# A change to a kernel

A Trainium2 kernel in raw Bass. Each change is traced through the code before it is run; then its result is given, and at the end why.

## The inputs

From the reference program:

~~~python
D_MODEL = 1024
BATCH = 1
SEQ = 512
DEPTH = 1
DEC_BATCH = 1
DEC_SEQ = 1024
PAST_LEN = 128
GRID_W = 64
N_Q_HEADS = 16
N_KV_HEADS = 4
HEAD_DIM = 64
Q_BLOCK = 128
ROPE_THETA = 10000.0
AXIS_DIM = HEAD_DIM // 2
Q_WIDTH = N_Q_HEADS * HEAD_DIM
KV_WIDTH = N_KV_HEADS * HEAD_DIM
SSM_WIDTH = 512
SSM_GROUP = 16
N_SSM_GROUPS = SSM_WIDTH // SSM_GROUP
SSM_STATE = 64
N_DIRECTIONS = 2
STEP_MIN = 1e-3
STEP_MAX = 1e-1
D_FF = 4 * D_MODEL
EPS = 1e-6
IN_WIDTH = Q_WIDTH + 2 * KV_WIDTH + SSM_WIDTH + 2 * D_MODEL
SPLIT_POINTS = (
    Q_WIDTH,
    Q_WIDTH + KV_WIDTH,
    Q_WIDTH + 2 * KV_WIDTH,
    Q_WIDTH + 2 * KV_WIDTH + SSM_WIDTH,
    Q_WIDTH + 2 * KV_WIDTH + SSM_WIDTH + D_MODEL,
)
kernel_name = "hybrid_gated_s5_axial_gqa_encoder"
_drawn_inputs = setup_inputs
def setup_inputs(seed: int = 0) -> dict:
    key = jax.random.key(seed)
    ks = jax.random.split(key, 24)
    f32 = jnp.float32
    def normal(k, shape, scale):
        return jax.random.normal(k, shape, f32) * scale
    n_idx = jnp.arange(SSM_STATE, dtype=f32)
    lam_shape = (DEPTH, N_DIRECTIONS, N_SSM_GROUPS, SSM_STATE)
    return {
        "x_prompt": jax.random.normal(ks[0], (BATCH, SEQ, D_MODEL), f32),
        "x_sample": jax.random.normal(ks[1], (DEC_BATCH, DEC_SEQ, D_MODEL), f32),
        "norm_mix": 1.0 + normal(ks[2], (DEPTH, D_MODEL), 0.02),
        "w_in": normal(ks[3], (DEPTH, D_MODEL, IN_WIDTH), D_MODEL ** -0.5),
        "q_norm": 1.0 + normal(ks[4], (DEPTH, HEAD_DIM), 0.02),
        "k_norm": 1.0 + normal(ks[5], (DEPTH, HEAD_DIM), 0.02),
        "w_attn_proj": normal(ks[6], (DEPTH, Q_WIDTH, D_MODEL), Q_WIDTH ** -0.5),
        "ssm_lambda_re": -0.5 + normal(ks[7], lam_shape, 0.01),
        "ssm_lambda_im": math.pi * n_idx + normal(ks[8], lam_shape, 0.01),
        "ssm_log_step": jax.random.uniform(ks[9], (DEPTH, N_DIRECTIONS, N_SSM_GROUPS), f32,
                                           math.log(STEP_MIN), math.log(STEP_MAX)),
        "ssm_b_re": normal(ks[10], (DEPTH, N_DIRECTIONS, N_SSM_GROUPS, SSM_STATE, SSM_GROUP), SSM_GROUP ** -0.5),
        "ssm_b_im": normal(ks[11], (DEPTH, N_DIRECTIONS, N_SSM_GROUPS, SSM_STATE, SSM_GROUP), SSM_GROUP ** -0.5),
        "ssm_c_re": normal(ks[12], (DEPTH, N_DIRECTIONS, N_SSM_GROUPS, SSM_GROUP, SSM_STATE), SSM_STATE ** -0.5),
        "ssm_c_im": normal(ks[13], (DEPTH, N_DIRECTIONS, N_SSM_GROUPS, SSM_GROUP, SSM_STATE), SSM_STATE ** -0.5),
        "ssm_d": normal(ks[14], (DEPTH, SSM_WIDTH), 1.0),
        "w_glu_a": normal(ks[15], (DEPTH, SSM_WIDTH, D_MODEL), SSM_WIDTH ** -0.5),
        "w_glu_b": normal(ks[16], (DEPTH, SSM_WIDTH, D_MODEL), SSM_WIDTH ** -0.5),
        "w_out": normal(ks[17], (DEPTH, D_MODEL, D_MODEL), D_MODEL ** -0.5),
        "norm_mlp": 1.0 + normal(ks[18], (DEPTH, D_MODEL), 0.02),
        "w_ff1": normal(ks[19], (DEPTH, D_MODEL, D_FF), D_MODEL ** -0.5),
        "w_ff2": normal(ks[20], (DEPTH, D_FF, D_MODEL), D_FF ** -0.5),
    }
def setup_inputs(seed=0):
    import zlib
    import numpy as np
    out = dict(_drawn_inputs(seed))
    spreads = {}
    factors = {'norm_mix': 8.0, 'q_norm': 8.0, 'k_norm': 8.0, 'ssm_lambda_re': 8.0, 'norm_mlp': 3.251}
    for name, (base, spread) in spreads.items():
        noise = np.random.default_rng([zlib.crc32(name.encode()), seed]).standard_normal(out[name].shape)
        drawn = base * np.exp(spread * noise) if base else spread * noise
        out[name] = __import__('jax').numpy.asarray(drawn.astype(out[name].dtype))
    for name, factor in factors.items():
        out[name] = (out[name] * factor).astype(out[name].dtype)
    return out
~~~

## The kernel

This version passes the check below. Parts that the changes do not touch are left out, as marked.

~~~python
import math
from contextlib import ExitStack
import numpy as np
import concourse.bass as bass
from concourse import mybir
ALU = mybir.AluOpType
ACT = mybir.ActivationFunctionType
AX = mybir.AxisListType
F32 = mybir.dt.float32
F32R = mybir.dt.float32r
P = 128
D_MODEL = 1024
D_FF = 4096
HEAD = 64
NQ, NKV = 16, 4
LEN_A, LEN_B = 512, 1024
TOK = LEN_A + LEN_B
BLK = 512
NBLK = TOK // BLK
KD = D_MODEL // P
# ... lines 21 to 24 left out
GROUPS, GC, STATE = 32, 16, 64
LN_EXP = "natural_log_exp_and_others"
Q_T, K_T, V_T, U_T, GA_T, GS_T = 0, 8, 10, 12, 16, 24
PROJ_T = 32
def f32(ap):
    return ap.bitcast(F32)
# ... lines 31 to 37 left out
QK_T = V_T
CH_A, CH_B = LEN_A // CHUNK, LEN_B // CHUNK
NCH = CH_A + CH_B
BATCH = 4
# ... lines 42 to 48 left out
        sem = lambda name: ctx.enter_context(nc.semaphore(name))
        self.u_v = [sem(f"stored_u_v{s}") for s in range(2)]
        self.gates = [sem(f"stored_gates{c}") for c in range(NBLK)]
        self.y = sem("stored_y")
        self.turn = sem("turn")
        self.attention = [sem(f"stored_attention{s}") for s in range(2)]
        self.stage = [ctx.enter_context(nc.sbuf_tensor(f"stage{s}", [P, TOK], F32)) for s in range(2)]
# ... lines 56 to 58 left out
        sb = lambda name, shape, dt=F32: ctx.enter_context(nc.sbuf_tensor(name, shape, dt))
        sem = lambda name: ctx.enter_context(nc.semaphore(name))
# ... lines 61 to 68 left out
        first, second = f32(self.k1[:, 0, LEN_A:TOK]), f32(block[2])
# ... lines 70 to 78 left out
        self.ones_set = sem("a_ones_set")
        self.max_mm = sem("a_max_mm")
        self.max_found = sem("a_max_found")
        self.y_ready = sem("s_y_ready")
# ... lines 83 to 112 left out
class Ahead:
    N_MIX = 6
    def __init__(self, nc, ctx, mid):
        sb = lambda name, shape, dt=F32: ctx.enter_context(nc.sbuf_tensor(name, shape, dt))
        sem = lambda name: ctx.enter_context(nc.semaphore(name))
        self.v = [sb(f"a_va{i}", [P, LEN_A // P, NKV, P], F32R) for i in range(2)]
        self.y_hi, self.y_lo = (t[:].rearrange("p k h d -> p k (h d)") for t in self.v)
        halves = lambda b: [b[:, i * KD * BLK:(i + 1) * KD * BLK].rearrange("p (k n) -> p k n", k=KD) for i in range(2)]
        self.a_hi, self.a_lo = halves(mid.block[0]), halves(mid.block[1])
        self.h_hi, self.h_lo = halves(mid.block[2])
# ... lines 123 to 128 stand in the diff
        self.mixlo_ready = sem("t_mixlo_ready")
        self.whi_ready = sem("t_whi_ready")
        self.wlo_ready = sem("t_wlo_ready")
# ... lines 132 to 135 left out
    def load_w(self, sp, w_tail, j):
        sp.dma_start(self.w_raw[j][:], w_tail[j]).then_inc(self.w_in_s[j], 16)
# ... lines 138 to 152 left out
def store_outputs(sp, mix_y, y, b_groups, done, chunk_toks=range(CHUNK)):
# ... lines 154 to 160 left out
        sb = lambda name, shape, dt=F32: ctx.enter_context(nc.sbuf_tensor(name, shape, dt))
        self.x_hi, self.x_lo, self.ident = mid.x_hi, mid.x_lo, mid.ident
        self.rs = sb("x_rs", [P, TOK])
        self.w_raw = [sb(f"w_raw{s}", [P, KD, P]) for s in range(2)]
        self.w_hi = [sb(f"w_hi{s}", [P, KD, P], F32R) for s in range(2)]
        self.w_lo = [sb(f"w_lo{s}", [P, KD, P], F32R) for s in range(2)]
# ... lines 167 to 182 left out
def project(nc, st, sh, x_t, w_in, gain, ones_d, qk_gain, head_mean_d, tables_d, lam_d, step_d, b_d, c_d, d_d,
            sign_d, ident_d, proj, roped):
    with ExitStack() as ctx:
        sb = lambda name, shape, dt=F32: ctx.enter_context(nc.sbuf_tensor(name, shape, dt))
        sem = lambda name: ctx.enter_context(nc.semaphore(name))
        x_hi, x_lo, rs, w_raw, w_hi, w_lo, stage = sh.x_hi, sh.x_lo, sh.rs, sh.w_raw, sh.w_hi, sh.w_lo, st.stage
        sq = sb("p1_sq", [P, 2, BLK])
# ... lines 190 to 219 left out
        acc = ctx.enter_context(nc.psum_tensor("p1_acc", [P, 6, BLK], F32))
# ... lines 221 to 225 left out
        w_in_s = [sem(f"p1_w_in{s}") for s in range(2)]
# ... lines 227 to 231 left out
        ln_done = sem("p1_ln_done")
# ... lines 233 to 235 left out
        whi_ready = sem("p1_whi_ready")
        wlo_ready = sem("p1_wlo_ready")
        summed = sem("p1_summed")
        evicted = sem("p1_evicted")
# ... lines 240 to 262 left out
        QK_PAIRS = QK_T // 2
        PAIRS_ = GA_T // 2
        NQK = NBLK * QK_T
        cols = lambda b: slice(b * BLK, (b + 1) * BLK)
        def all_pairs(eng, pair):
            pair(0, False, True)
            pair(1, True, True)
# ... lines 270 to 277 stand in the diff
        def means_due(i, r):
            if is_first(i):
                return (0, 1) if r == 5 else ()
            if isinstance(i, int) and i == 1 and r < 2:
                return (2 * r - 4, 2 * r - 3)
            return (r - MEAN_LAG,)
        ACT_SQ = 5
# ... lines 285 to 291 left out
        with nc.Block() as block:
            @block.sync
            def _(sp):
                def load_w(m, s):
                    sp.dma_start(w_raw[s][:], w_in[m]).then_inc(w_in_s[s], 16)
# ... lines 297 to 332 left out
                def pair(i, behind, own):
                    for r in range(6):
# ... lines 335 to 344 left out
                        if has(i, k, behind, own):
                            sp.wait_ge(lo_ready, 6 * i + (k + 1))
                            rows, tok = place(i, k)
# ... lines 348 to 354 stand in the diff
                for s in range(2):
                    sp.wait_ge(hi_out[s], 16 * (NQK // 2))
# ... lines 357 to 362 stand in the diff
                act.sem_inc(hln_done, 1)
                act.wait_ge(gain_in, 16)
                act.wait_ge(eps_set, 2)
                def high(s, count):
                    act.wait_ge(w_in_s[s], count)
                    act.activation(w_hi[s][:], w_raw[s][:], ACT.Copy).then_inc(whi_ready, 1)
                def split(b, k):
                    act.wait_ge(x_in[b][k // 2], 16 if b < 2 else 32)
                    act.activation(x_hi[b][:, k], x_tile(b, k), ACT.Identity,
                                   scale=g[:, k:k + 1]).then_inc(xhi_ready, 1)
# ... lines 373 to 400 left out
                def pair(i, behind, own):
                    first = is_first(i)
                    if behind and not own:
                        act.wait_ge(angle_ready, 1)
                        act.activation(mag[:], z[:, 0], ACT.Exp).then_inc(polar_ready, 1)
                        act.activation(sh.ratio[:], z[:, 0], ACT.Exp, scale=float(CHUNK)).then_inc(polar_ready, 1)
                        act.activation(unit[:, 0, 1], ang[:, 0], ACT.Sin).then_inc(polar_ready, 1)
# ... lines 408 to 414 stand in the diff
                            act.wait_ge(evicted, 6 * i + (6 + r + 1))
                            if not first or r >= 2:
                                act.wait_ge(hmean_ready, 6 * i + (r - 1))
                            act.activation(sq[:, r % 2], stage[r // 3][:, cols(r % 3)],
                                           ACT.Square).then_inc(hsq_ready, 1)
                        k = r - MEAN_LAG
                        if has(i, k, behind, own):
# ... lines 422 to 427 left out
                            act.activation(head_rs[:, k % 2], head_rs[:, k % 2], ACT.Exp,
                                           scale=-0.5).then_inc(hrs_ready, 1)
# ... lines 430 to 537 left out
            def _(dve):
# ... lines 539 to 592 left out
                def pair(i, behind, own, kinds=(0, 0)):
                    first = is_first(i)
                    for r in range(6):
# ... lines 596 to 601 left out
                        dve.tensor_tensor(stage[s][:, cols(b)], acc[:, r], rs[:, cols(b)],
                                          ALU.mult).then_inc(evicted, 1)
# ... lines 604 to 606 left out
                        if has(i, k, behind, own):
                            rope(i, k, kinds[int(k >= 0)])
                        if has(i, k - 1, behind, own):
# ... lines 610 to 616 stand in the diff
                    def link(ins):
                        n_link[0] += 1
# ... lines 619 to 637 left out
                pair(1, True, True)
                with dve.Fori(2, K_T // 2) as i:
# ... lines 640 to 646 stand in the diff
                def x_means(b):
                    if b == 0:
                        pe.wait_ge(ones_in, 16)
                    if b == 2:
                        pe.wait_ge(ln_done, 2)
# ... lines 652 to 689 left out
def gates_and_states(nc, st, sh, mid, ps, w_in, proj, mix, roped):
    with ExitStack() as ctx:
        sb = lambda name, shape, dt=F32: ctx.enter_context(nc.sbuf_tensor(name, shape, dt))
        sem = lambda name: ctx.enter_context(nc.semaphore(name))
        N = BATCH * NCH
        W = BATCH * 8 * GC
        R_OUT = 32 + GC
        w_raw, w_hi, w_lo = sh.w_raw, sh.w_hi, sh.w_lo
        gate = sb("s_gate", [P, 2, BLK])
# ... lines 699 to 722 left out
        S_BANK, Y_BANK, G_BANK = 0, 4, 6
# ... lines 724 to 739 left out
        y_done = sem("s_y_done")
        y_ready = mid.y_ready
        w_in_s = [sem(f"g_w_in{s}") for s in range(2)]
        whi_ready = sem("g_whi_ready")
        wlo_ready = sem("g_wlo_ready")
        summed = sem("g_summed")
        evicted = sem("g_evicted")
        stored = st.gates
        BATCHES = GROUPS // BATCH
# ... lines 749 to 751 left out
        class Batch:
            def __init__(self, i, o):
                self.i, self.o, self.par = i, o, o % 2
            def times(self, m, c):
                return self.o * m + c if self.i is None else self.i * (2 * m) + (self.o * m + c)
            def next(self):
                return Batch(self.i, self.o + 1)
# ... lines 759 to 766 left out
        with nc.Block() as block:
            @block.sync
            def _(sp):
# ... lines 770 to 776 left out
                                         ).then_inc(u_in[b.par], 16)
# ... lines 778 to 783 stand in the diff
                for s in range(2):
                    sp.wait_ge(st.u_v[s], 16 * (GA_T - QK_T) // 2)
                load_u(Batch(None, 0))
                def batch(b, first, last):
                    def store_gate(r):
# ... lines 789 to 803 stand in the diff
                                     resp[:, :, 7 - s:15 - s].rearrange("p g l c -> p g (l c)")
                                     ).then_inc(local_in, 16)
                    store_gate(3)
                    if not last:
                        sp.wait_ge(y_out, b.times(PER_U, 16))
# ... lines 809 to 824 left out
                mid.place_max(sp, 1, 1)
# ... lines 826 to 835 stand in the diff
                                   ps[:, Y_BANK:Y_BANK + 2, 0:2 * NCH].rearrange("p b (g k) -> p b g k", g=2),
                                   ACT.Gelu_apprx_tanh).then_inc(y_ready, 1)
                def decays(b):
                    act.wait_ge(in_ready, b.times(1, 1))
# ... lines 840 to 870 left out
                act.wait_ge(h_ready, BATCHES)
                act.activation(st.stage[0][:], sh.rs[:], ACT.Copy)
# ... lines 873 to 879 stand in the diff
                    n_link = [(0, 12, 18)[part]]
                    def link(ins):
                        n_link[0] += 1
                        ins.then_inc(g_done, 1)
                        pool.wait_ge(g_done, b.times(G_LINKS, n_link[0]))
                    if part == 0:
                        pool.wait_ge(par_ready, b.times(1, 1))
# ... lines 887 to 902 left out
                def batch(b, first, last):
                    def low(s):
                        pool.wait_ge(whi_ready, b.times(2, s + 3))
                        pool.tensor_tensor(w_lo[s][:], w_raw[s][:], f32(w_hi[s][:]),
                                           ALU.subtract).then_inc(wlo_ready, 1)
                    if not last:
                        low(0)
                        for part in range(3):
                            rotations(b.next(), part)
# ... lines 912 to 917 stand in the diff
            @block.vector
# ... lines 919 to 1022 left out
            def _(pe):
                pe.sem_inc(y_done, 1)
                flat = lambda t: t.rearrange("p l c -> p (l c)")
                def gate_tile(b, r):
                    s, c = divmod(r, NBLK)
                    if c == 0:
                        pe.wait_ge(whi_ready, b.times(2, s + 1))
                        pe.wait_ge(wlo_ready, b.times(2, s + 1))
                    pe.wait_ge(evicted, b.times(GB, r + 1))
                    for k in range(KD):
# ... lines 1033 to 1047 stand in the diff
                        outputs(Batch(b.i, b.o - 1))
                    pe.wait_ge(in_ready, b.times(1, 1))
                    for x in range(2):
                        for j in range(BATCH):
                            mm = pe.transpose(ps[:, S_BANK + x, j * P:(j + 1) * P], flat(in_t[x][:, j]), sh.ident[:])
                        mm.then_inc(t_done, 1)
# ... lines 1054 to 1057 left out
                    for j in range(BATCH):
                        for x in range(2):
                            mm = pe.matmul(ps[:, S_BANK + j, x * NCH:(x + 1) * NCH], in_w[:, x, j], u[b.par][:, j],
# ... lines 1061 to 1064 left out
                    for j in range(BATCH):
                        for x in range(2):
                            mm = pe.matmul(ps[0:R_OUT, Y_BANK, j * P:(j + 1) * P], bbar_b[:, x, j],
# ... lines 1068 to 1071 left out
                def first_max(u_):
                    pe.wait_ge(mid.q_in[u_], 48)
                    for j in range(4):
                        if u_ and j < 2:
                            pe.wait_ge(evicted, BATCHES * GB + 2)
                        elif u_:
                            pe.wait_ge(mid.max_found, 2 + j - 1)
                        pe.matmul(ps[:, first_bank(u_, j)], mid.max_query(u_, j), mid.k1[:, u_, 0:LEN_A],
                                  start=True, stop=True).then_inc(mid.max_mm, 1)
                all_batches(pe, batch)
# ... lines 1082 to 1089 stand in the diff
                    mid.turn_v(pe, ps[:, S_BANK + 2 + i], i)
QKP = 4
LAG = 3
def attention(nc, st, mid, fore, ps, roped, mix_y, mix, mix_t, w_tail):
    with ExitStack() as ctx:
        sb = lambda name, shape, dt=F32: ctx.enter_context(nc.sbuf_tensor(name, shape, dt))
        sem = lambda name: ctx.enter_context(nc.semaphore(name))
        k1, k2, q1, q2, nmax = mid.k1, mid.k2, mid.q1, mid.q2, mid.nmax
        v1, v2 = ([fore.v[i], sb(f"a_v{i + 1}", [P, LEN_B // P, NKV, P], F32R)] for i in range(2))
# ... lines 1099 to 1106 stand in the diff
        v_turned = mid.v_turned
        q_in, nmax_in, max_mm, max_found = mid.q_in, mid.nmax_in, mid.max_mm, mid.max_found
        stored = st.attention
        v1_ready = sem("a_v1_ready")
        v2_ready = sem("a_v2_ready")
        scored = sem("a_scored")
        exp_done = sem("a_exp_done")
# ... lines 1114 to 1122 stand in the diff
                self.v1, self.v2 = v1[v], v2[v]
        A = Seq(0, 0, LEN_A // P, 4, 0, 0, 0)
        B = Seq(16, 16 * A.n, LEN_B // P, 8, LEN_A // P, 1, 1)
        SEQS = (A, B)
# ... lines 1127 to 1132 left out
        LN_STEP, RDEN_STEP, SCALE_STEP = LAG, LAG + 1, LAG + 2
# ... lines 1134 to 1140 left out
        def wait_plo(eng, quad, s, back):
            if s == 1:
                eng.wait_ge(plo_dve, quad + (1 if back else 2))
# ... lines 1144 to 1150 stand in the diff
            c, half = divmod(i, 2)
            return t[min(c, 1)][:, max(4 * c - 4, 0):max(4 * c - 4, 0) + 4, 2 * half:2 * half + 2, 0:HEAD]
# ... lines 1153 to 1156 left out
        def left_over(sq, off):
            return range(off // sq.n, -1, -1)
# ... lines 1159 to 1162 left out
        with nc.Block() as block:
            @block.sync
            def _(sp):
                def store(u, kv, head, blk):
                    sp.wait_ge(normed, u + 3)
                    sp.dma_start(mix[head][:, bass.ds(blk * BLK, BLK)], o[kv % 2][:]).then_inc(stored[kv % 2], 16)
# ... lines 1169 to 1189 left out
                for sq in SEQS:
                    n_blk = sq.iters // 4
                    for bi in range(n_blk):
# ... lines 1193 to 1216 left out
                        if sq is A:
                            iteration(1, False, False)
                            iteration(2, False, False)
                        else:
# ... lines 1221 to 1230 stand in the diff
                def four_steps(i):
                    for s, phi_done, n in ((0, phi_dve, 1), (2, phi_dve, 2), (3, phi_act, 2)):
                        pool.wait_ge(phi_done, 2 * i + n)
                        pool.wait_ge(pv_done, QKP * i + (s + 1))
                        pool.tensor_tensor(p_lo[s][:], p32[s][:], f32(p_hi[s][:]),
                                           ALU.subtract).then_inc(plo_pool, 1)
# ... lines 1237 to 1240 left out
                for n in range(4):
                    four_steps(FIRST_B + 6 + n)
                    part = slice(2 * n, 2 * n + 2)
                    low = pool.tensor_tensor(fore.w_lo[0][:, part], fore.w_raw[0][:, part],
                                             f32(fore.w_hi[0][:, part]), ALU.subtract)
                low.then_inc(fore.wlo_ready, 1)
                with pool.Fori(FIRST_B + 10, FOURS) as i:
# ... lines 1248 to 1255 stand in the diff
                def ln_sums(u, s):
                    act.wait_ge(normed, u + 1)
                    act.activation(den[s][:], ps[HEAD:P, O_BANK + s], ACT.Ln).then_inc(ln_done, 1)
                def exp_sums(u, s):
                    act.wait_ge(ln_done, u + 1)
                    act.activation(den[s][:], den[s][:], ACT.Exp, scale=-1.0).then_inc(rden_done, 1)
                for i in range(2):
                    split_v(i)
                for sq in SEQS:
                    def iteration(it, last):
                        for kv in range(NKV):
                            for kt in range(sq.n):
# ... lines 1268 to 1270 left out
                                act.activation(p32[kt % QKP][:], ps[:, ST_BANK + kt % 2], ACT.Exp,
                                               scale=HEAD ** -0.5).then_inc(exp_done, 1)
# ... lines 1273 to 1291 left out
                                if d:
                                    act.wait_ge(pv_done, step + (1 + QKP - LAG))
                                    ln_sums(it * 4 + (sq.u0 + kv - d), (kv + d) % 2)
                                d = due(sq, RDEN_STEP, it, kv, kt)
                                if d:
# ... lines 1297 to 1303 stand in the diff
                        exp_sums(last_unit - d, (1 + d) % 2)
            @block.vector
            def _(dve):
                dve.sem_inc(normed, 2)
                dve.sem_inc(plo_dve, 1)
                def find_max(sq, u, s, j):
# ... lines 1310 to 1314 left out
                    dve.tensor_reduce(nmax[s][:, j:j + 1], src, AX.X if sq is A else AX.XY, ALU.max,
                                      negate=True).then_inc(max_found, 1)
                def low_v(i):
                    dve.wait_ge(v1_ready, i + 1)
                    dve.tensor_tensor(v_place(v2, i), v_from(i), f32(v_place(v1, i)),
# ... lines 1320 to 1326 stand in the diff
                    dve.wait_ge(stored[s], half)
                    dve.tensor_tensor(o[s][:], ps[0:HEAD, O_BANK + s], den[s][:],
                                      ALU.mult).then_inc(normed, 1)
                for sq in SEQS:
                    def iteration(it, last):
                        for kv in range(NKV):
                            for kt in range(sq.n):
# ... lines 1334 to 1350 left out
                                if d:
                                    scale_out(it * 4 + (sq.u0 + kv - d), (kv + d) % 2)
                                ahead = next_seq(sq, last, kv)
                                if ahead:
                                    per = sq.n // 4
# ... lines 1356 to 1362 stand in the diff
                pe.sem_inc(pv_done, QKP)
                def max_part(sq, u, s, kt):
# ... lines 1365 to 1370 left out
                    mm = pe.matmul(ps[:, bank], mid.max_query(s, j),
# ... lines 1372 to 1374 left out
                def output(sq, unit, s, kt, step, quad):
                    wait_plo(pe, quad, kt % QKP, False)
                    if kt == 0:
                        pe.wait_ge(normed, unit + 1)
                    out = ps[:, O_BANK + s % 2]
                    first, last = kt == 0, kt == sq.n - 1
                    pe.matmul(out, sq.v1[:, kt, s], p_hi[kt % QKP][:], start=first, stop=False)
                    pe.matmul(out, sq.v2[:, kt, s], p_hi[kt % QKP][:], start=False, stop=False)
                    pe.matmul(out, sq.v1[:, kt, s], p_lo[kt % QKP][:], start=False,
# ... lines 1384 to 1391 stand in the diff
                            ahead, s_ahead = unit + 2, (kv + 2) % 4
                            sq_ahead = next_seq(sq, last, kv)
                            n_of = lambda k: it + (sq.u0 // 4 + 1 + (1 if k >= NKV else 0))
                            pe.wait_ge(nmax_in[kv], n_of(kv) * 16)
                            pe.wait_ge(q_in[kv], n_of(kv) * 48)
                            if sq_ahead is not sq and sq_ahead:
                                pe.wait_ge(k_first_in[1], 32 * NKV)
                            if sq_ahead:
                                pe.wait_ge(q_in[s_ahead], n_of(kv + 2) * 48)
                            for kt in range(sq.n):
                                step = it * (4 * sq.n) + (sq.s0 + kv * sq.n + kt)
                                tile = sq.kt0 + kt
                                pe.wait_ge(exp_done, step + 1)
# ... lines 1405 to 1407 left out
                                pe.matmul(out, k2[0:HEAD + 1, kv, keys], q2[kv][0:HEAD + 1], start=False,
                                          stop=True).then_inc(scored, 1)
# ... lines 1410 to 1416 stand in the diff
                                    for part in range(sq_ahead.n // sq.n):
                                        max_part(sq_ahead, ahead, s_ahead, kt * (sq_ahead.n // sq.n) + part)
                                i = v_part(V_TURN, sq, it, kv, kt)
                                if i is not None:
# ... lines 1421 to 1429 left out
                    for kt in range(sq.n - LAG, sq.n):
                        output(sq, sq.u0 + 4 * sq.iters - 1, 3, kt, sq.s0 + (4 * sq.iters - 1) * sq.n + kt,
                               four(sq, sq.iters - 1, 3, kt))
# ... lines 1433 to 1439 stand in the diff
        h_hi, h_lo, y_hi, y_lo, a_hi, a_lo = fore.h_hi, fore.h_lo, fore.y_hi, fore.y_lo, fore.a_hi, fore.a_lo
        x1 = sb("t_x1", [P, KD, BLK])
        w_raw = fore.w_raw
        w_hi = fore.w_hi + [sb("t_whi1", [P, KD, P], F32R)]
        w_lo = fore.w_lo + [sb("t_wlo1", [P, KD, P], F32R)]
# ... lines 1445 to 1450 left out
        rs = sb("t_rs", [P, BLK])
# ... lines 1452 to 1459 stand in the diff
        w_in_s, mixhi_ready, mixlo_ready = fore.w_in_s, fore.mixhi_ready, fore.mixlo_ready
        whi_ready, wlo_ready = fore.whi_ready, fore.wlo_ready
# ... lines 1462 to 1469 left out
        merge_step = sem("t_merge_step")
# ... lines 1471 to 1473 left out
        x1_ready = sem("t_x1_ready")
# ... lines 1475 to 1477 left out
        sq_step = sem("t_sq_step")
        mean_done = sem("t_mean_done")
        ln_done = sem("t_ln_done")
# ... lines 1481 to 1485 left out
        alo_ready = sem("t_alo_ready")
        f2_added = sem("t_f2_added")
# ... lines 1488 to 1491 left out
        N_MIX, chunk = fore.N_MIX, fore.chunk
# ... lines 1493 to 1498 left out
        gates = proj[GA_T:GS_T + KD].rearrange("(t m) p n -> m p t n", t=2)
        with nc.Block() as block:
            @block.sync
            def _(sp):
                def load_w(j, s):
                    sp.dma_start(w_raw[s][:], w_tail[j]).then_inc(w_in_s[s], 16)
                def next_w(b, j, s):
                    sp.wait_ge(wlo_ready, b * TAIL_T + j + 3)
                    load_w(j + 2, s)
                sp.sem_inc(y_out, 16)
                for c in range(NBLK):
                    sp.wait_ge(st.gates[c], 16 * (2 * KD) + 16)
                for s in range(2):
# ... lines 1512 to 1517 stand in the diff
                        sp.wait_ge(sg_ready, b * KD + 1)
                    else:
                        sp.wait_ge(mixlo_ready, b * N_MIX + c - 1)
# ... lines 1521 to 1571 left out
            def _(pool):
                def low(i, s):
                    pool.wait_ge(whi_ready, 2 * i + (s + 1))
                    pool.wait_ge(w_in_s[s], 16 * i + 16)
                    pool.tensor_tensor(w_lo[s][:], w_raw[s][:], f32(w_hi[s][:]),
                                       ALU.subtract).then_inc(wlo_ready, 1)
                low(0, 1)
                with pool.Fori(1, NBLK * TAIL_T // 2 + 1) as i:
                    for s in range(2):
# ... lines 1581 to 1587 stand in the diff
                def w_high(b, j, s):
                    act.wait_ge(w_in_s[s], b * (8 * TAIL_T) + (j - s) * 8 + 16)
                    act.wait_ge(summed, b * TAIL_T + j + 1)
                    act.activation(w_hi[s][:], w_raw[s][:], ACT.Copy).then_inc(whi_ready, 1)
# ... lines 1592 to 1597 left out
                def one_block(b, more_blocks):
# ... lines 1599 to 1625 left out
                    for kind, q, j0 in SECT:
# ... lines 1627 to 1652 left out
                        elif more_blocks and (kind, q) in PREFETCH:
                            for i in range(PAIRS):
                                pair(i)
                                c = PREFETCH[kind, q] + i
                                if c < N_MIX:
                                    act.wait_ge(summed, b * TAIL_T + H_FREE + 2)
                                    act.wait_ge(mix_in[c % 2], b * 48 + (c // 2 + 1) * 16)
                                    act.activation(chunk(c)[1], g_raw[c % 2][:], ACT.Copy).then_inc(mixhi_ready, 1)
                        else:
                            with act.Fori(0, PAIRS) as i:
                                pair(i)
# ... lines 1664 to 1673 stand in the diff
                    _, hi, lo = chunk(c)
                    dve.wait_ge(mixhi_ready, b * N_MIX + c + 1)
                    dve.tensor_tensor(lo, src, f32(hi), ALU.subtract).then_inc(mixlo_ready, 1)
# ... lines 1677 to 1682 stand in the diff
                    with dve.Fori(0, KD // 2) as i:
                        for s in range(2):
                            mm = b * KD + 2 * i + s
# ... lines 1686 to 1688 left out
                            dve.wait_ge(mhi_ready, mm + 1)
# ... lines 1690 to 1755 left out
            def _(pe):
# ... lines 1757 to 1760 left out
                def product(bank, s, x_hi, x_lo, k0=0, n=KD, each=None, done=True):
                    for k in range(n):
                        if each:
                            each(k)
                        mm = three_products(pe, ps[:, bank], w_hi[s][:, k0 + k], w_lo[s][:, k0 + k],
                                            x_hi[:, k], x_lo[:, k], k == 0, k == n - 1)
                    if done:
                        mm.then_inc(summed, 1)
# ... lines 1769 to 1772 left out
                def one_block(b, more_blocks):
                    with pe.Fori(0, KD // 2) as i:
                        for s in range(2):
                            pe.wait_ge(mixlo_ready, b * N_MIX + 2)
                            pe.wait_ge(f2_added, b * (4 * KD) + 2)
                            m = b * KD + 2 * i + s
                            pe.wait_ge(merge_step, m * 3 + 3)
# ... lines 1780 to 1788 stand in the diff
                            pe.wait_ge(x1_ready, b * KD + 2 * i + (s + 1))
                            product(O_BANK + s, s, a_hi[0], a_lo[0], each=(
                                lambda k: pe.wait_ge(mlo_ready, b * KD + k + 2))
                                if first and s == 0 else None)
# ... lines 1793 to 1816 left out
def encoder_layer(nc, ap, y_t):
    scratch = lambda name, shape: nc.dram_tensor(name, shape, F32).ap()
    proj = scratch("proj_scratch", [PROJ_T, P, TOK])
    roped = scratch("roped_scratch", [2, NQ + NKV, HEAD, TOK])
    mix = scratch("mix_scratch", [12, P, TOK])
    with ExitStack() as sems:
        st = Stores(nc, sems)
        mids = sems.enter_context(ExitStack())
        bank_use = sems.enter_context(ExitStack())
        mid = Middle(nc, mids, st)
        with ExitStack() as ctx:
            sh = Shared(nc, ctx, mid)
            project(nc, st, sh, ap["x_t"], ap["w_in_t"], ap["norm_mix_t"], ap["model_mean"], ap["qk_gain"],
                    ap["head_mean"], ap["rope"], ap["lam"], ap["log_step"], ap["ssm_b"], ap["ssm_c"],
                    ap["ssm_d_t"], ap["direction"], ap["identity"], proj, roped)
            banks = bank_use.enter_context(nc.psum_tensor("banks", [P, 8, BLK], F32))
            gates_and_states(nc, st, sh, mid, banks, ap["w_in_t"], proj, mix, roped)
# ... lines 1834 to 1841 stand in the diff
def tail_stream(w_attn, w_glu_a, w_glu_b, w_out, w_ff1, w_ff2):
# ... lines 1843 to 1893 left out
    y_t = nc.dram_tensor("y_t", (NBLK, P, KD, BLK), F32, kind="ExternalOutput").ap()
# ... lines 1895 to 1902 left out
~~~

## The check

Each version is built for the chip and then run in the instruction-level simulator with its race detector on. The run must end, and the outputs must be finite and agree with the reference within bounds. A version can fail by a data race, a semaphore race, a deadlock, NaN or inf, wrong values, a read of memory that it has not written, or a refusal by the build. The simulator fills memory that was never written with NaN and refuses most reads of bytes that still belong to an earlier tile.

## Change 1, to the kernel above

~~~diff
--- before.py
+++ after.py
@@ -123,6 +123,10 @@
         self.w_raw = [sb(f"t_wraw{s}", [P, KD, P]) for s in range(2)]
         self.w_hi = [sb("t_whi0", [P, KD, P], F32R)]
         self.w_lo = [sb("t_wlo0", [P, KD, P], F32R)]
+        self.den = [sb(f"a_den{s}", [HEAD, BLK]) for s in range(2)]
+        self.ln_done = sem("a_ln_done")
+        self.rden_done = sem("a_rden_done")
+        self.normed = sem("a_normed")
         self.w_in_s = [sem(f"t_w_in{s}") for s in range(2)]
         self.first_in = sem("t_first_in")
         self.mixhi_ready = sem("t_mixhi_ready")
@@ -270,8 +274,10 @@
             with eng.Fori(2, QK_PAIRS) as i:
                 pair(i, True, True)
             pair(QK_PAIRS, True, False)
-            with eng.Fori(QK_PAIRS + 1, PAIRS_) as i:
+            for i in range(QK_PAIRS + 1, PAIRS_):
                 pair(i, False, False)
+        def is_last(i):
+            return isinstance(i, int) and i == PAIRS_ - 1
         def is_first(i):
             return isinstance(i, int) and i == 0
         MEAN_LAG, ROPE_LAG, LO_LAG = 2, 3, 4
@@ -348,7 +354,7 @@
                             sp.dma_start(rows_of(1)[rows, tok], f32(r_lo[:, k % 2])).then_inc(lo_out[k % 2], 16)
                     if behind and not own:
                         sp.dma_start(bb_in, b_d).then_inc(b_in, 16)
-                    for s in range(2) if not own else ():
+                    for s in range(1 if is_last(i) else 2) if not own else ():
                         sp.wait_ge(evicted, 6 * i + (6 + 3 * s + 3))
                         sp.dma_start(proj[2 * i + s], stage[s][:]).then_inc(stored[s], 16)
                 all_pairs(sp, pair)
@@ -357,6 +363,7 @@
                     sp.wait_ge(lo_out[s], 16 * (NQK // 2))
                 sp.wait_ge(b_in, 16)
                 sp.wait_ge(cc_in, 16)
+                sp.wait_ge(w_in_s[1], 16 * (PAIRS_ + 1))
             @block.scalar
             def _(act):
                 act.preload_act_table_set(LN_EXP)
@@ -408,7 +415,7 @@
                         act.activation(unit[:, 0, 0], ang[:, 1], ACT.Sin, scale=-1.0,
                                        bias=half_pi[:, 0:1]).then_inc(polar_ready, 1)
                     for r in range(6):
-                        if r in (2, 5):
+                        if r == 2 or r == 5 and not is_last(i):
                             act.wait_ge(summed, 6 * i + (r + 1))
                             high(r // NBLK, 16 * i + 32)
                         if has(i, r, behind, own):
@@ -610,7 +617,7 @@
                             low_half(i, k - 1)
                         if has(i, k, behind, own):
                             rope_sum(i, k)
-                        if b == 2 and not (first and r == 2):
+                        if b == 2 and not (first and r == 2) and not (is_last(i) and r == 5):
                             low(s, 2 * i + (s + 3))
                 def angles():
                     n_link = [0]
@@ -640,7 +647,7 @@
                     pair(i, True, True)
                 pair(K_T // 2, True, True, (0, 1))
                 pair(QK_PAIRS, True, False, (1, 1))
-                with dve.Fori(QK_PAIRS + 1, PAIRS_) as i:
+                for i in range(QK_PAIRS + 1, PAIRS_):
                     pair(i, False, False)
             @block.tensor
             def _(pe):
@@ -778,6 +785,7 @@
                 def store_y(b):
                     sp.wait_ge(y_ready, b.times(1, 2))
                     store_outputs(sp, y_dst, u[b.par], group_slice(b), y_out)
+                sp.dma_start(proj[GA_T - 1], st.stage[1][:]).then_inc(st.u_v[1], 16)
                 sp.sem_inc(y_out, 16)
                 for c in range(NBLK):
                     sp.sem_inc(stored[c], 16)
@@ -789,15 +797,20 @@
                         sp.wait_ge(evicted, b.times(GB, r + 3))
                         sp.dma_start(proj[b.times(2, GA_T + r // NBLK)][:, cols(r % NBLK)],
                                      gate[:, r % 2]).then_inc(stored[r % NBLK], 16)
+                    def load_w(s):
+                        sp.wait_ge(wlo_ready, b.times(2, s + 1))
+                        sp.dma_start(w_raw[s][:], w_in[b.times(2, GA_T + 2 + s)]).then_inc(w_in_s[s], 16)
                     if not last:
-                        for s in range(2):
-                            sp.wait_ge(wlo_ready, b.times(2, s + 1))
-                            sp.dma_start(w_raw[s][:], w_in[b.times(2, GA_T + 2 + s)]).then_inc(w_in_s[s], 16)
+                        load_w(0)
+                        if not first:
+                            load_w(1)
                     store_gate(0)
                     if not first:
                         store_y(Batch(b.i, b.o - 1))
                     store_gate(1)
                     store_gate(2)
+                    if first:
+                        load_w(1)
                     sp.wait_ge(resp_ready, b.times(1, 1))
                     for s in range(CHUNK):
                         sp.dma_start(local[s * GC:(s + 1) * GC],
@@ -826,10 +839,11 @@
                 mid.load_v(sp, proj, 1, slice(LEN_A, TOK))
             @block.scalar
             def _(act):
+                act.sem_inc(evicted, 2)
+                act.sem_inc(whi_ready, 1)
+                act.sem_inc(y_ready, 1)
                 act.preload_act_table(ACT.Gelu_apprx_tanh)
-                act.sem_inc(whi_ready, 2)
-                act.sem_inc(evicted, 2)
-                act.sem_inc(y_ready, 1)
+                act.activation(w_hi[1][:], w_raw[1][:], ACT.Copy).then_inc(whi_ready, 1)
                 def gelu(b):
                     act.wait_ge(y_done, b.times(1, 2))
                     act.activation(u[b.par].rearrange("p (b g) k -> p b g k", b=2),
@@ -873,7 +887,7 @@
                 gelu(Batch(None, BATCHES - 1))
             @block.gpsimd
             def _(pool):
-                pool.sem_inc(wlo_ready, 2)
+                pool.sem_inc(wlo_ready, 1)
                 POWERS = (16, 32, 64)
                 G_LINKS = 6 * len(POWERS) + 1
                 def rotations(b, part):
@@ -912,6 +926,8 @@
                         low(1)
                 for part in range(3):
                     rotations(Batch(None, 0), part)
+                pool.wait_ge(whi_ready, 2)
+                pool.tensor_tensor(w_lo[1][:], w_raw[1][:], f32(w_hi[1][:]), ALU.subtract).then_inc(wlo_ready, 1)
                 all_batches(pool, batch)
                 pool.wait_ge(summed, BATCHES * GB - 1)
                 pool.memset(f32(mid.k2[HEAD:HEAD + 1]), 1.0).then_inc(mid.ones_set, 1)
@@ -1033,15 +1049,16 @@
                         mm = three_products(pe, ps[:, G_BANK + r % 2], w_hi[s][:, k], w_lo[s][:, k],
                                             sh.x_hi[c][:, k], sh.x_lo[c][:, k], k == 0, k == KD - 1)
                     mm.then_inc(summed, 1)
-                def outputs(b):
+                def outputs(b, groups_=range(BATCH)):
                     pe.wait_ge(local_in, b.times(16 * CHUNK, 16 * CHUNK))
                     pe.wait_ge(h_ready, b.times(1, 1))
-                    for j in range(BATCH):
+                    for j in groups_:
                         out = ps[:, Y_BANK + j // 2, (j % 2) * NCH:(j % 2 + 1) * NCH]
                         pe.matmul(out, local[:, j], u[b.par][:, j], start=True, stop=False)
                         pe.matmul(out, flat(out_w[:, 0, j]), groups(gin[0])[:, j], start=False, stop=False)
                         mm = pe.matmul(out, flat(out_w[:, 1, j]), groups(gin[1])[:, j], start=False, stop=True)
-                    mm.then_inc(y_done, 1)
+                    if j == BATCH - 1:
+                        mm.then_inc(y_done, 1)
                 def batch(b, first, last):
                     gate_tile(b, 0)
                     if not first:
@@ -1082,8 +1099,9 @@
                 pe.wait_ge(mid.k_first_in[0], 32)
                 pe.wait_ge(resp_ready, BATCHES)
                 first_max(0)
+                outputs(Batch(None, BATCHES - 1), range(BATCH // 2))
                 first_max(1)
-                outputs(Batch(None, BATCHES - 1))
+                outputs(Batch(None, BATCHES - 1), range(BATCH // 2, BATCH))
                 pe.wait_ge(mid.v_in, 32)
                 pe.wait_ge(mid.max_found, 2 + 4)
                 for i in range(2):
@@ -1099,8 +1117,7 @@
         p32 = [sb(f"a_p32{s}", [P, BLK]) for s in range(QKP)]
         p_hi = [sb(f"a_phi{s}", [P, BLK], F32R) for s in range(QKP)]
         p_lo = [sb(f"a_plo{s}", [P, BLK], F32R) for s in range(QKP)]
-        den = [sb(f"a_den{s}", [HEAD, BLK]) for s in range(2)]
-        o = st.o
+        den, o = fore.den, st.o
         ST_BANK, O_BANK, MX_BANK = 0, 2, 4
         V_BANK = (O_BANK, O_BANK + 1, MX_BANK, MX_BANK + 1, MX_BANK, MX_BANK + 1)
         k_first_in, k_in, ones_set = mid.k_first_in, mid.k_in, mid.ones_set
@@ -1114,9 +1131,7 @@
         phi_dve, phi_act = sem("a_phi_dve"), sem("a_phi_act")
         plo_dve, plo_pool = sem("a_plo_dve"), sem("a_plo_pool")
         pv_done = sem("a_pv_done")
-        ln_done = sem("a_ln_done")
-        rden_done = sem("a_rden_done")
-        normed = sem("a_normed")
+        ln_done, rden_done, normed = fore.ln_done, fore.rden_done, fore.normed
         class Seq:
             def __init__(self, u0, s0, n, iters, kt0, blk0, v):
                 self.u0, self.s0, self.n, self.iters, self.kt0, self.blk0 = u0, s0, n, iters, kt0, blk0
@@ -1144,7 +1159,7 @@
             else:
                 eng.wait_ge(plo_pool, 3 * quad + ((0, None, 1, 2)[s] + (1 if back else 4)))
         V_TURN = {(1, 2): 2, (1, 3): 3, (2, 2): 4, (2, 3): 5}
-        V_SPLIT = {(1, 3): 2, (2, 0): 3, (2, 3): 4, (3, 0): 5}
+        V_SPLIT = {(1, 2): 2, (1, 3): 3, (2, 2): 4, (2, 3): 5}
         def v_part(table, sq, it, kv, kt):
             return table.get((kv, kt)) if sq is A and isinstance(it, int) and it == 0 else None
         def v_place(t, i):
@@ -1221,10 +1236,11 @@
                             with sp.Fori(1, 3) as g:
                                 iteration(g, False, False)
                         iteration(3, False, True)
-                    store(sq.u0 + 4 * sq.iters - 1, NKV - 1, NQ - 1, sq.blk0 + n_blk - 1)
+                    if sq is A:
+                        store(sq.u0 + 4 * sq.iters - 1, NKV - 1, NQ - 1, sq.blk0 + n_blk - 1)
             @block.gpsimd
             def _(pool):
-                for t, value in ((v1[0], 1.0), (v2[0], 0.0), (v1[1], 1.0)):
+                for t, value in ((v1[0], 1.0), (v2[0], 0.0), (v1[1], 1.0), (v2[1], 0.0)):
                     pool.memset(f32(t[:, :, :, HEAD:P]), value).then_inc(ones_set, 1)
                 pool.sem_inc(plo_pool, 3)
                 pool.sem_inc(fore.wlo_ready, 2)
@@ -1248,8 +1264,8 @@
                     four_steps(i)
             @block.scalar
             def _(act):
+                act.sem_inc(exp_done, 2)
                 act.preload_act_table_set(LN_EXP)
-                act.sem_inc(exp_done, 2)
                 def split_v(i):
                     act.wait_ge(v_turned, i + 1)
                     act.activation(v_place(v1, i), v_from(i), ACT.Copy).then_inc(v1_ready, 1)
@@ -1297,7 +1313,7 @@
                                     exp_sums(it * 4 + (sq.u0 + kv - d), (kv + d) % 2)
                     for_iterations(act, sq, iteration)
                     last_unit = sq.u0 + 4 * sq.iters - 1
-                    for d in left_over(sq, RDEN_STEP):
+                    for d in left_over(sq, RDEN_STEP) if sq is A else ():
                         if d in left_over(sq, LN_STEP):
                             act.wait_ge(pv_done, sq.s0 + 4 * sq.iters * sq.n + QKP)
                             ln_sums(last_unit - d, (1 + d) % 2)
@@ -1320,7 +1336,6 @@
                                       ALU.subtract).then_inc(v2_ready, 1)
                 for i in range(2):
                     low_v(i)
-                dve.memset(f32(v2[1][:, :, :, HEAD:P]), 0.0).then_inc(ones_set, 1)
                 def scale_out(u, s):
                     dve.wait_ge(rden_done, u + 1)
                     half = (u - s) * 8
@@ -1356,7 +1371,7 @@
                                     if kt % per == per - 1:
                                         find_max(ahead, it * 4 + (sq.u0 + kv + 2), (kv + 2) % 4, kt // per)
                     for_iterations(dve, sq, iteration)
-                    for d in left_over(sq, SCALE_STEP):
+                    for d in left_over(sq, SCALE_STEP) if sq is A else ():
                         scale_out(sq.u0 + 4 * sq.iters - 1 - d, (1 + d) % 2)
             @block.tensor
             def _(pe):
@@ -1384,8 +1399,7 @@
                               stop=last).then_inc(pv_done, 1)
                 for n, sq in enumerate(SEQS):
                     pe.wait_ge(k_in[n], (16, 32 + 16 * NKV)[n])
-                    if sq is A:
-                        pe.wait_ge(ones_set, 1)
+                    pe.wait_ge(ones_set, (1, 5)[n])
                     def iteration(it, last):
                         for kv in range(NKV):
                             unit = it * 4 + (sq.u0 + kv)
@@ -1410,7 +1424,7 @@
                                 if sq is A and isinstance(it, int) and it == 0:
                                     if kv == 0 and kt == LAG:
                                         pe.wait_ge(v2_ready, 2)
-                                        pe.wait_ge(ones_set, 5)
+                                        pe.wait_ge(ones_set, 3)
                                     if kv >= 2 and kt < 2:
                                         pe.wait_ge(v2_ready, 2 * kv - 1 + kt)
                                 if sq_ahead:
@@ -1433,7 +1447,7 @@
 TAIL_T = 2 * KD + KD + 2 * (D_FF // P)
 QUART = 8
 MLP_ORDER = [("f1", 0), ("f1", 1), ("f2", 0), ("f1", 2), ("f2", 1), ("f1", 3), ("f2", 2), ("f2", 3)]
-def tail(nc, st, fore, mix, proj, x_t, w_tail, gain, ones_d, y_t):
+def tail(nc, st, fore, ps, mix, proj, x_t, w_tail, gain, ones_d, y_t):
     with ExitStack() as ctx:
         sb = lambda name, shape, dt=F32: ctx.enter_context(nc.sbuf_tensor(name, shape, dt))
         sem = lambda name: ctx.enter_context(nc.semaphore(name))
@@ -1452,8 +1466,8 @@
         gn = sb("t_gain", [P, KD])
         eps = sb("t_eps", [P, 1])
         ones = sb("t_ones", [P, P])
-        ps = ctx.enter_context(nc.psum_tensor("t_ps", [P, 8, BLK], F32))
-        A_BANK, G_BANK, O_BANK, F1_BANK, F2_BANK, MEAN = 0, 2, 6, 0, 2, 4
+        A_BANK, G_BANK, O_BANK, F1_BANK, F2_BANK, MEAN = 0, 4, 2, 0, 2, 4
+        LAST_BANK, LAST_UNIT, s_last = 3, NBLK * NQ - 1, 1
         const_in = sem("t_const_in")
         eps_set = sem("t_eps_set")
         act_turn = sp_turn = st.turn
@@ -1512,6 +1526,9 @@
                     sp.dma_start(g_raw[s][:], gates[s][:, :, 0:BLK]).then_inc(g_in[s], 16)
                 sp.dma_start(gn[:], gain).then_inc(const_in, 16)
                 sp.dma_start(ones[:], ones_d).then_inc(const_in, 16)
+                sp.wait_ge(fore.normed, LAST_UNIT + 3)
+                sp.dma_start(mix[0:8].rearrange("t p n -> (t p) n")[D_MODEL - HEAD:D_MODEL, TOK - BLK:TOK],
+                             st.o[s_last][:]).then_inc(st.attention[s_last], 16)
                 def mix_chunk(b, c):
                     s, blk = c % 2, bass.ds(b * BLK, BLK)
                     if c < 2:
@@ -1581,7 +1598,10 @@
                         low(i, s)
             @block.scalar
             def _(act):
-                act.preload_act_table(ACT.Sigmoid)
+                act.activation(fore.den[s_last][:], ps[HEAD:P, LAST_BANK], ACT.Ln).then_inc(fore.ln_done, 1)
+                act.wait_ge(fore.ln_done, LAST_UNIT + 1)
+                act.activation(fore.den[s_last][:], fore.den[s_last][:], ACT.Exp,
+                               scale=-1.0).then_inc(fore.rden_done, 1)
                 act.sem_inc(relu_ready, 2)
                 for sem_ in (sg_ready, mhi_ready, ahi_ready):
                     act.sem_inc(sem_, 1)
@@ -1664,10 +1684,11 @@
                 all_blocks(act, one_block)
             @block.vector
             def _(dve):
+                dve.sem_inc(f2_added, 2)
+                dve.sem_inc(merge_step, 6)
                 dve.memset(eps[:], EPS).then_inc(eps_set, 1)
-                for s_ in (x1_ready, alo_ready, f2_added, sq_step):
+                for s_ in (x1_ready, alo_ready, sq_step):
                     dve.sem_inc(s_, 2)
-                dve.sem_inc(merge_step, 6)
                 for s_ in (merged32, mlo_ready, tsq_ready):
                     dve.sem_inc(s_, 1)
                 def mix_low(b, c, src):
@@ -1677,6 +1698,11 @@
                 for c in range(2, N_MIX):
                     for k in range(2):
                         fore.low(dve, c, k)
+                    if c == 2:
+                        dve.wait_ge(fore.rden_done, LAST_UNIT + 1)
+                        dve.wait_ge(st.attention[s_last], 16 * (NBLK * NQ // 2 - 1))
+                        dve.tensor_tensor(st.o[s_last][:], ps[0:HEAD, LAST_BANK], fore.den[s_last][:],
+                                          ALU.mult).then_inc(fore.normed, 1)
                 dve.wait_ge(const_in, 32)
                 def one_block(b, more_blocks):
                     x_rs = st.stage[0][:, bass.ds(b * BLK, BLK)]
@@ -1780,9 +1806,9 @@
                             weights(b, 4 * i + 2 * s)
                             product(G_BANK + 2 * s, 0, y_hi, y_lo, 0, 4, done=False)
                             product(G_BANK + 2 * s + 1, 0, y_hi, y_lo, 4, 4)
-                            pe.wait_ge(mixlo_ready, b * N_MIX + N_MIX)
                             weights(b, 4 * i + (2 * s + 1))
-                            product(A_BANK + s, 1, h_hi, h_lo)
+                            product(A_BANK + s, 1, h_hi, h_lo, each=(
+                                lambda k: pe.wait_ge(mixlo_ready, b * N_MIX + k // 2 + 3)))
                     def out_pair(i, first=False):
                         for s in range(2):
                             weights(b, 2 * i + (S2 + s))
@@ -1834,8 +1860,7 @@
         fore = Ahead(nc, mids, mid)
         attention(nc, st, mid, fore, banks, roped, by_channel(mix[8:12]),
                   mix[0:8].rearrange("t p n -> (t p) n").rearrange("(h d) n -> h d n", d=HEAD), mix, ap["w_tail_t"])
-        bank_use.close()
-        tail(nc, st, fore, mix, proj, ap["x_t"], ap["w_tail_t"], ap["norm_mlp_t"], ap["model_mean"], y_t)
+        tail(nc, st, fore, banks, mix, proj, ap["x_t"], ap["w_tail_t"], ap["norm_mlp_t"], ap["model_mean"], y_t)
 def tiles(w):
     k, m = w.shape
     return w.reshape(k // P, P, m // P, P).transpose(2, 1, 0, 3)
~~~

### Trace

1. Diff inventory.
- `Ahead`: now owns `den` (2 x [64,512] f32, 4 KiB per partition) and semaphores `ln_done`, `rden_done`, `normed`.
- `project`: pairs 6 and 7 are unrolled; pair 7 drops its store of `stage[1]`, its ACT `high` and its DVE `low` for s=1; SP waits `w_in_s[1]`.
- `gates_and_states`: stores `proj[15]`, builds `w_hi[1]` and `w_lo[1]`, delays the first `load_w(1)`, and splits the last `outputs`.
- `attention`: the last unit's Ln, Exp, scaling and store are dropped; the `v2[1]` memset moves to Pool; `ones_set` thresholds and `V_SPLIT` change.
- `tail`: uses the shared PSUM tensor with G=4, O=2; finishes the last unit; waits `mixlo_ready` per k.
- `encoder_layer`: `bank_use.close()` goes, `banks` is passed on.

2. Does `is_last` ever see a register? `all_pairs` and the DVE loop both become Python `range(6, 8)`, so i=7 is an int on the printed paths. Its new name is a closure, defined before use.

3. `w_raw[1]`. The dropped ACT call waited for 16*7+32 = 144. The new SP wait is 16*(8+1) = 144, so tile 17 has landed before the block ends. No project product needs tile 17's high part: `low(s, 2i+(s+3))` shows tile m matching count m+1, and the last product is tile 15. The loads' own waits are left out.

4. `proj[15]`. Pairs 5, 6 and 7 give three stores per slot. Slot 1 now gets two in `project` and one in gates, issued before `sp.wait_ge(st.u_v[s], 16 * 3)`. It reaches 48 exactly, and `load_u` follows. The last `evicted` writes of `stage[1]` are ordered by the block boundary, the same boundary that carries `sh.rs` and `w_hi` to the next block.

5. Gates weights.
- `whi_ready` is 1, then 2 after the ACT copy. `wlo_ready` is 1, then 2 after Pool, which waits for `whi_ready` 2. PE tile r=0 needs 1 and 1; r=3 needs 2 and 2, so it cannot see an unbuilt `w_hi[1]`.
- Only ACT and only Pool raise the two counters. Operands are SBUF, legal for Pool.
- SP's first `load_w(1)` waits `wlo_ready` 2, so the overwrite of `w_raw[1]` follows both readers.

6. Could the delayed `load_w(1)` cycle? It stands after `store_gate(2)`, `evicted` >= 5, three evictions. Tiles 0 to 2 use only s=0. Replacing `w_hi[1]` needs the products r=3 to 5 finished, and product r=5 itself waits for `evicted` 6, so those evictions must precede the next `high(1)`. Pool's batch 0 waits for `whi_ready` 3 only after producing `wlo_ready` 2. ACT's order is left out, but no printed wait closes a ring.

7. Split `outputs`. Groups 0 and 1 write bank 4, groups 2 and 3 bank 5; `y_done` rises only with j=3, so gelu sees both. `resp_ready` 8 is waited before either half, freeing bank 4 of the response. `first_max(1)` sits between them, with j<2 guarded by gate eviction, the rest by `max_found`. The new order puts `h_ready` 8 before unit 1's maxima. A cycle would need DVE to require those maxima before the last state; its lines are left out. Bank names from `first_bank` are also unseen, though both maxima formerly ran before all outputs.

8. `ones_set`. Gates gives 1; Pool adds `v1[0]` (2), `v2[0]` (3), `v1[1]` (4), `v2[1]` (5). A's first output waits for 3, which names exactly its two tensors. B waits for 5 before any B value read. All four attention increments are now Pool's, in order. `low_v` writes only columns 0:HEAD, the memset HEAD:P.

9. `V_SPLIT` now equals `V_TURN`. Can ACT at step 6 block PE's turn at step 6?
- PE first wants `exp_done` 7, which with the initial 2 means exps 0 to 4. Its lagged output is step 3, whose exp is three steps old. At step 10 the output is step 7; at step 11, step 8 wants `normed` 3, unit 0's scale at DVE step 4+5 = 9.
- Turn 2 writes bank 4 and turn 3 bank 5. The `v2_ready` waits at kv>=2, kt<2 (3, 4, 5, 6) fit maxima kept at bank 4+kt, so the turn depends on a maximum two steps old, not on the same step's `find_max`.
- The ACT and DVE lines around the split and the high parts are left out. What is printed makes no ring.

10. Last attention unit. B has u0=16 and 8 iterations: last unit 47, s=1, bank 2+1 = 3. `left_over` for B gives only d=0 at offsets 3, 4 and 5, so exactly this unit is deferred. `LAST_UNIT` = 48-1 = 47 and `LAST_BANK` = 3 agree.
- Ln makes `ln_done` 48, Exp waits for 48, `rden_done` becomes 48, DVE waits for 48, `normed` becomes 2+48 = 50, and SP waits for 50.
- DVE's reuse wait is 16*23 = 368; the removed formula gives (47-1)*8 = 368.
- The destination rows 960:1024, tokens 1024:1536 are head 15, block 2.
- Ln reads PSUM partitions 64:128 into 64 SBUF partitions, the form used before. The DVE multiply has one PSUM input.

11. Tail cycle: SP waits for `normed`, DVE runs `fore.low` for chunk 2 first. Does that low need an SP load issued later? The prefetch count `b * 48 + (c // 2 + 1) * 16` is 16 for block 1's first chunk at b=0, so block 0 uses no `mix_in` load. ACT starts with Ln and Exp, waiting on nothing else. No cycle appears.
- Who holds back the reads of `mix`? The tail's initial waits show only gates; the attention wait lies in left-out lines. The final total of 16*24 is unchanged, so an existing full wait includes the moved store.

12. Banks in tail: A 0,1; O 2,3; G 4 to 7; F1 0,1; F2 from 2; MEAN 4.
- Bank 3, first block: PE's first O write needs merged low parts from DVE, which follow its multiply in DVE order and, through `rden_done`, ACT's read.
- O then F2: F2 needs F1, which needs all x1 tiles, which empties O. Next block: `f2_added` b*32+2, with initial 2, says every F2 addition is over before G, hence before O.
- MEAN at bank 4 follows the outputs, hence all merges. G's next write there follows the whole MLP.
The PSUM page's collision rule is by bank and quadrant; these dependencies satisfy it on the printed lines.

13. `mixlo_ready` per k: y is four k-tiles, chunks 0 and 1; h is eight, chunks 2 to 5. Tile k lies in chunk k//2+2, finished at count k//2+3: 3 at k=0, 4 at k=3, 6 at k=7. `each(k)` runs before the three products. Whether `fore.low` counts once per chunk is left out, but the old total of 6 fits that.

14. Resources: tail gains 4 KiB of `den` and three semaphores, while PSUM stays one 8-bank tensor. Its SBUF total cannot be formed from the printed lines. As for dropping the Sigmoid preload, the ScalarE page says that a pass of the compiler back end puts a load before every activation that needs one.

15. Weighing: no fault was found. The riskiest new access is the tail's read of bank 3 and write of `st.o[1]`, closed by `dve.wait_ge(fore.rden_done, LAST_UNIT + 1)` and the 368 wait. Residual risk lies in the tail's space and unseen ordering. The forecast is a pass.

Verdict before the run: it passes the check (chance of passing: 80 in 100).

### Result

The version failed with a data race.

~~~text
RaceCondition: Single-core race (core 0)
WRITE(a_v2) without proper synchronization with prior op READ(s_gate) that updates stored_gates2 to 272, but this WRITE only waited on stored_gates2 >= 256. The prior op is SDMA packets on HWDGE queue of SP (qSPDynamicHW) engines 0,1,2,3,4,5,6,7,8,9,10,11,12,13,14,15 (#491 on engine 0).
Prior Instruction I-3416 :  SP DMACopy wait:S[g_evicted]>=50 out=[dt.float32@proj_scratch_set+6095872:[[1536, 128], [1, 512]]] in=[dt.float32@s_gate_set+512:[[1024, 128], [1, 512]]] queue=qSPDynamicHW mode=Copy oob_is_err=True cce_op=AluOpType.bypass single_packet=False ant_dge_precooked=True  update:S[stored_gates2]+=16
Current Instruction I-6159 :  PL Memset out=[dt.float32@a_v2_set+64:[[4096, 128], [128, 32], [1, 64]]] mode=Const constant=0  update:S[a_ones_set]++1
~~~

## Trying a fix

The current write is Pool's memset of `v2[1]` (`a_v2`, columns from 64). The prior read is SP's last gate store: 6095872 = 31 * 196608 + 1024, so tile 31, `c` = 2, `gate[:, 1]`. `stored_gates2` starts at 16 and gains two stores in each of 8 batches: 272. Only 256 is known at the write, so that last read may still be running in reused bytes. The change moved this memset from behind DVE's `low_v` calls, hence behind `v1_ready` 2, to Pool's start, where nothing waits; moving `den` into `Ahead` likely also shifted `a_v2`. Pool needs 272 on every gate semaphore, the count that the tail's SP already uses. Waiting in front of the whole loop covers `v1[1]` too, and `v1_ready` 2 restores the order that was lost.

~~~diff
--- before.py
+++ after.py
@@ -1241,4 +1241,7 @@
             @block.gpsimd
             def _(pool):
+                for c in range(NBLK):
+                    pool.wait_ge(st.gates[c], 16 * (2 * KD) + 16)
+                pool.wait_ge(v1_ready, 2)
                 for t, value in ((v1[0], 1.0), (v2[0], 0.0), (v1[1], 1.0), (v2[1], 0.0)):
                     pool.memset(f32(t[:, :, :, HEAD:P]), value).then_inc(ones_set, 1)
~~~

All 48 gate stores are issued before attention, so 272 is reachable and implies their reads ended. `v1_ready` 2 needs only the two turns made in gates and ACT's first splits, neither of which needs Pool's memsets, so no ring forms. No space or count changes. The remaining risk is another buffer under the shifted tensors, such as one read by a y store, or a second fault in the tail; that keeps the chance moderate. Chance of passing: 66 in 100.

The patched version passed the check.

The run confirms that the added waits close the race and that no deadlock or further fault shows in the simulator; the patched version was not run on a chip. The gate counts order the memset after the read that the message names. `pool.wait_ge(v1_ready, 2)` is more order than the message asks for. The count of 48 gate stores rests on the tail's printed total and the message's 272, since the last stores of a batch stand in left-out lines; so do the bodies behind `v_turned`, on which the claim that no ring forms rests. No run tested whether `den` shifted `a_v2`.

## Why change 1 failed

The deciding rule is the DMA page's: only the full completion count shows that all of a DMA has finished. A block's end orders engines, not a DMA in flight on SP's queue. In the passing kernel the memset came later, and `a_den` was not yet allocated ahead of `a_v2`. Other addresses likely protected it. On a chip the memset could put zeros into the gate tile being stored; how often is not run.

The trace in hindsight. Step 8 stopped short, though its counts hold. It took up the moved line `(v2[1], 0.0)` only as an `ones_set` count and a set of columns. It asked who reads the memset's result, not who still used the bytes beneath it. Step 1 had recorded the move from DVE, but no step listed the waits that DVE had passed before it and Pool had not.

The printed code shows the risk. `gate = sb("s_gate", [P, 2, BLK])` is scoped to `gates_and_states`, and its stores are counted on `stored[r % NBLK]`. In the failing version the printed wait for their full count comes only in `tail`, while `a_v2` is allocated once `s_gate` is released.

Step 1 recorded the new owner of `den`, and step 14 counted its space, but neither noted that allocating it earlier can move `a_v2` to other bytes. Step 15 is false in its forecast of a pass: it named the tail's bank 3 read and `st.o[1]` write as the riskiest new access and passed over the memset. Step 4 leans on the block boundary for engine work. The same reliance does not extend to a DMA on SP's queue still reading a released buffer. The patched version puts the missing waits in Pool's own stream.

To carry over. When a first write to a newly allocated buffer moves to another engine or to the start of a block, or an allocation before it changes, list the DMAs that may still read released buffers of the previous scope. Where the bytes may overlap, find what shows that each one has finished, such as a wait for its full completion count, either in the new writer's own stream or in another engine's stream at a point that the new write is ordered after.
